# A change to a kernel

A Trainium2 kernel in Tile. Each change is traced through the code before it is run; then its result is given, and at the end why.

## The inputs

From the reference program:

~~~python
D_MODEL = 1024
BATCH = 1
SEQ = 256
DEPTH = 2
CHUNK = 64
MEM_LEN = 256
QBLOCK = 128
EPS = 1e-6
DIFF_HEADS = 4
DIFF_DK = 64
DIFF_DV = 2 * DIFF_DK
DIFF_SCALE = DIFF_DK ** -0.5
MLA_HEADS = 4
MLA_NOPE = 128
MLA_ROPE = 64
MLA_DV = 128
MLA_Q_LORA = 256
MLA_KV_LORA = 128
MLA_SCALE = (MLA_NOPE + MLA_ROPE) ** -0.5
ROPE_BASE = 10000.0
EVEN_SPLITS = (DIFF_HEADS * 2 * DIFF_DK, DIFF_HEADS * 2 * DIFF_DK, DIFF_HEADS * DIFF_DV, MLA_Q_LORA, MLA_KV_LORA, MLA_ROPE)
EVEN_IN = sum(EVEN_SPLITS)
EVEN_MIX = DIFF_HEADS * DIFF_DV + MLA_HEADS * MLA_DV
SB_HEADS = 16
SB_DH = 64
SB_WIDTH = SB_HEADS * SB_DH
SB_SCALE = SB_DH ** -0.5
XA_HEADS = 4
XA_DH = D_MODEL // XA_HEADS
D_FF = 4 * D_MODEL
N_EVEN = (DEPTH + 1) // 2
N_ODD = DEPTH // 2
kernel_name = 'chunk_causal_hybrid_diff_mla_stickbreak'
_drawn_inputs = setup_inputs
def setup_inputs(seed: int = 0) -> dict:
    key = jax.random.key(seed)
    ks = iter(jax.random.split(key, 40))
    def nrm(shape, scale):
        return jax.random.normal(next(ks), shape, jnp.float32) * scale
    def gain(shape):
        return 1.0 + nrm(shape, 0.02)
    L, E, O, D = DEPTH, N_EVEN, N_ODD, D_MODEL
    return {
        'x': nrm((BATCH, SEQ, D), 1.0),
        'mem': nrm((BATCH, MEM_LEN, D), 1.0),
        'ev_norm': gain((E, D)),
        'ev_w_in': nrm((E, D, EVEN_IN), D ** -0.5),
        'diff_lq1': nrm((E, DIFF_DK), 0.1),
        'diff_lk1': nrm((E, DIFF_DK), 0.1),
        'diff_lq2': nrm((E, DIFF_DK), 0.1),
        'diff_lk2': nrm((E, DIFF_DK), 0.1),
        'diff_subln': gain((E, DIFF_DV)),
        'mla_g_cq': gain((E, MLA_Q_LORA)),
        'mla_w_uq': nrm((E, MLA_Q_LORA, MLA_HEADS * (MLA_NOPE + MLA_ROPE)), MLA_Q_LORA ** -0.5),
        'mla_g_ckv': gain((E, MLA_KV_LORA)),
        'mla_w_ukv': nrm((E, MLA_KV_LORA, MLA_HEADS * (MLA_NOPE + MLA_DV)), MLA_KV_LORA ** -0.5),
        'ev_w_out': nrm((E, EVEN_MIX, D), EVEN_MIX ** -0.5),
        'od_norm': gain((O, D)),
        'sb_w_in': nrm((O, D, 3 * SB_WIDTH), D ** -0.5),
        'sb_w_out': nrm((O, SB_WIDTH, D), SB_WIDTH ** -0.5),
        'xa_norm': gain((L, D)),
        'xa_mem_norm': gain((L, D)),
        'xa_wq': nrm((L, D, D), D ** -0.5),
        'xa_wkv': nrm((L, D, 2 * D), D ** -0.5),
        'xa_wo': nrm((L, D, D), D ** -0.5),
        'mlp_norm': gain((L, D)),
        'mlp_w1': nrm((L, D, D_FF), D ** -0.5),
        'mlp_w2': nrm((L, D_FF, D), D_FF ** -0.5),
        'final_norm': gain((D,)),
    }
def setup_inputs(seed=0):
    import zlib
    import numpy as np
    out = dict(_drawn_inputs(seed))
    spreads = {}
    factors = {'ev_norm': 2.723,
     'diff_lk1': 3.028,
     'diff_lq2': 3.193,
     'diff_subln': 4.658,
     'mla_g_cq': 8.0,
     'mla_g_ckv': 8.0,
     'od_norm': 6.231,
     'xa_norm': 8.0,
     'xa_mem_norm': 8.0,
     'final_norm': 2.793}
    for name, (base, spread) in spreads.items():
        noise = np.random.default_rng([zlib.crc32(name.encode()), seed]).standard_normal(out[name].shape)
        drawn = base * np.exp(spread * noise) if base else spread * noise
        out[name] = __import__('jax').numpy.asarray(drawn.astype(out[name].dtype))
    for name, factor in factors.items():
        out[name] = (out[name] * factor).astype(out[name].dtype)
    return out
~~~

## The kernel

This version passes the check below. Parts that the changes do not touch are left out, as marked.

~~~python
from contextlib import ExitStack
import numpy as np
import concourse.bass as bass
import concourse.tile as tile
from concourse import mybir
from concourse._compat import with_exitstack
F32 = mybir.dt.float32
F32R = mybir.dt.float32r
AF = mybir.ActivationFunctionType
ALU = mybir.AluOpType
AX = mybir.AxisListType
P = 128
T = 256
D = 1024
KT = D // P
EPS = 1e-6
NEG = -1.0e30
LAMBDA_INIT = 0.8 - 0.6
MLA_SCALE = 192.0 ** -0.5
C_ID, C_PERM, C_ONE = 0, 128, 256
C_COS, C_SIN = 384, 640
C_ALIBI = 896
C_MLA = 1920
C_SB = 2176
C_SCAN = 2304
C_END = 3072
G_EV, G_XA, G_MLP, G_OD, G_FIN, G_MEM = 0, (8, 32), (16, 40), 24, 48, (56, 64)
G_SUB, G_CQ, G_CKV = 72, 73, 75
G_END = 76
class Norm:
    def __init__(self, kb, gain, split=True):
        self.kb, self.gain = kb, gain
        if split:
            self.hi = kb.act.tile([P, KT, T], F32R, name="act_hi", tag="act")
            self.lo = kb.act.tile([P, KT, T], F32R, name="act_lo", tag="act")
        self.acc = kb.k1.tile([P, T], F32, name="acc", tag="k1")
        self.first = True
        self.split = split
    def part(self, src, kt):
        kb = self.kb
        nc = kb.nc
        g = kb.gains[:, self.gain + kt:self.gain + kt + 1]
        if self.split:
            nc.scalar.activation(out=self.hi[:, kt, :], in_=src, func=AF.Copy, scale=g)
            nc.vector.scalar_tensor_tensor(out=self.lo[:, kt, :], in0=src, scalar=g,
                                           in1=self.hi[:, kt, :].bitcast(F32),
                                           op0=ALU.mult, op1=ALU.subtract)
        if self.first:
            nc.scalar.activation(out=self.acc, in_=src, func=AF.Square)
            self.first = False
        else:
            sq = kb.k1.tile([P, T], F32, name="sq", tag="k1")
            nc.scalar.activation(out=sq, in_=src, func=AF.Square)
            nc.gpsimd.tensor_tensor(out=self.acc, in0=self.acc, in1=sq, op=ALU.add)
    def finish(self, out=None):
        return self.kb.rsqrt_mean([self.acc], D, out=out)
class Builder:
    def __init__(self, ctx, tc, aps, out):
        self.tc, self.nc, self.aps, self.out = tc, tc.nc, aps, out
        pool = lambda name, bufs, **kw: ctx.enter_context(tc.tile_pool(name=name, bufs=bufs, **kw))
        self.const = pool("const", 1)
        self.raw = pool("raw", 5)
        self.whp = pool("whp", 5)
        self.wlp = pool("wlp", 5)
        self.act = pool("act", 9)
        self.k1 = pool("k1", 6)
        self.k2 = pool("k2", 10)
        self.k4 = pool("k4", 5)
        self.rt = pool("rt", 3)
        self.tiny = pool("tiny", 16)
        self.mm = pool("mm", 2, space=bass.MemoryType.PSUM)
        self.big = pool("big", 2, space=bass.MemoryType.PSUM)
        self.sm = pool("sm", 2, space=bass.MemoryType.PSUM)
    def t1(self, name):
        return self.k1.tile([P, T], F32, name=name, tag="k1")
    def t2(self, name, dt=F32):
        return self.k2.tile([P, 2, T], dt, name=name, tag="k2")
    def t4(self, name):
        return self.k4.tile([P, 4, T], F32, name=name, tag="k4")
    def tn(self, name):
        return self.tiny.tile([P, 8], F32, name=name, tag="tiny")
    def ps_mm(self):
        return self.mm.tile([P, 2, T], F32, name="ps_mm", tag="mm")
    def ps_sm(self):
        return self.sm.tile([P, 2, T], F32, name="ps_sm", tag="sm")
    def ps_big(self):
        return self.big.tile([P, 2, 512], F32, name="ps_big", tag="big")
    def unit(self, name, i, width=1024):
        nc = self.nc
        raw = self.raw.tile([P, 1024], F32, name="raw", tag="raw")[:, :width]
        wh = self.whp.tile([P, 1024], F32R, name="wh", tag="wh")[:, :width]
        wl = self.wlp.tile([P, 1024], F32R, name="wl", tag="wl")[:, :width]
        nc.sync.dma_start(out=raw, in_=self.aps[name][i])
        nc.scalar.copy(out=wh, in_=raw)
        nc.vector.tensor_tensor(out=wl, in0=raw, in1=wh.bitcast(F32), op=ALU.subtract)
        return wh, wl
    def passes(self, out, pairs, start=True, stop=True, **kw):
        n = len(pairs)
        for i, ((lh, ll), (rh, rl)) in enumerate(pairs):
            mm = self.nc.tensor.matmul
            mm(out, lhsT=lh, rhs=rh, start=start and i == 0, stop=False, **kw)
            mm(out, lhsT=lh, rhs=rl, start=False, stop=False, **kw)
            mm(out, lhsT=ll, rhs=rh, start=False, stop=stop and i == n - 1, **kw)
    def split_into(self, hi, lo, src):
        self.nc.scalar.copy(out=hi, in_=src)
        self.nc.vector.tensor_tensor(out=lo, in0=src, in1=hi.bitcast(F32), op=ALU.subtract)
    def rsqrt_mean(self, accs, n, out=None, w=T):
        nc = self.nc
        full = w == T
        ps = self.sm.tile([P, 512], F32, name="ps_sum", tag="sm")
        k = len(accs)
        for i, a in enumerate(accs):
            nc.tensor.matmul(ps[:, 0:w], lhsT=self.ones, rhs=a, start=i == 0, stop=i == k - 1)
        if full:
            for tt in range(2):
                for i, a in enumerate(accs):
                    nc.tensor.matmul(ps[:, w + tt:w + tt + 1], lhsT=a[:, tt * P:(tt + 1) * P],
                                     rhs=self.ones[:, 0:1], start=i == 0, stop=i == k - 1)
            w += 2
        if out is not None:
            r = out
        elif full:
            r = self.rt.tile([P, 258], F32, name="r", tag="rt")
        else:
            r = self.k2.tile([P, 512], F32, name="r", tag="k2")
        ms = self.k2.tile([P, 512], F32, name="ms", tag="k2")[:, :w]
        y = self.k2.tile([P, 512], F32, name="y", tag="k2")[:, :w]
        nc.vector.tensor_scalar(out=ms, in0=ps[:, 0:w], scalar1=1.0 / n, scalar2=EPS,
                                op0=ALU.mult, op1=ALU.add)
        nc.scalar.activation(out=y, in_=ms, func=AF.Ln)
        nc.scalar.activation(out=y, in_=y, func=AF.Exp, scale=-0.5)
        nc.vector.tensor_tensor(out=ms, in0=ms, in1=y, op=ALU.mult)
        nc.vector.tensor_tensor(out=ms, in0=ms, in1=y, op=ALU.mult)
        nc.vector.tensor_scalar(out=ms, in0=ms, scalar1=-0.5, scalar2=1.5, op0=ALU.mult, op1=ALU.add)
        nc.vector.tensor_tensor(out=r[:, 0:w], in0=y, in1=ms, op=ALU.mult)
        return r
    def bc2(self, r):
        return r[:, None, 0:T].broadcast_to([P, 2, T])
    def proj_t(self, units, n, ps, i):
        wh, wl = units
        self.passes(ps[:, i, :], [((wh[:, kt * P:(kt + 1) * P], wl[:, kt * P:(kt + 1) * P]),
                                   (n.hi[:, kt, :], n.lo[:, kt, :])) for kt in range(KT)])
    def proj_pair(self, name, i, n):
        ps = self.ps_mm()
        for k in range(2):
            self.proj_t(self.unit(name, i + k), n, ps, k)
        return ps
    def proj_nat(self, name, i, n):
        ps = self.ps_mm()
        halves = [self.unit(name, i), self.unit(name, i + 1)]
        for tt in range(2):
            pairs = []
            for kt in range(KT):
                wh, wl = halves[kt // 4]
                s = slice((kt % 4) * T, (kt % 4 + 1) * T)
                ts = slice(tt * P, (tt + 1) * P)
                pairs.append(((n.hi[:, kt, ts], n.lo[:, kt, ts]), (wh[:, s], wl[:, s])))
            self.passes(ps[:, tt, :], pairs)
        return ps
    def evac_nat(self, dst, ps, r):
        for tt in range(2):
            self.nc.scalar.activation(out=dst[:, tt, :], in_=ps[:, tt, :], func=AF.Copy,
                                      scale=r[:, T + tt:T + tt + 1])
    def out_proj(self, name, o, nxt):
        for nt in range(KT):
            u = self.unit(name, nt)
            ps = self.ps_mm()
            self.proj_t(u, o, ps, 0)
            h = self.hT[:, nt, :]
            self.nc.vector.tensor_tensor(out=h, in0=ps[:, 0, :], in1=h, op=ALU.add)
            nxt.part(h, nt)
    def mem_start(self, l):
        raws = []
        for i in range(2):
            m = self.raw.tile([P, 1024], F32, name="raw", tag="raw")
            self.nc.sync.dma_start(out=m, in_=self.aps["memT"][i])
            raws.append(m)
        if l == 0:
            self.mem_norm = [Norm(self, G_MEM[0]), None]
        else:
            self.mem_norm[1] = Norm(self, G_MEM[1]) if False else self.split_only(G_MEM[1])
        n = self.mem_norm[l]
        for kt in range(KT):
            src = raws[kt // 4][:, (kt % 4) * T:(kt % 4 + 1) * T]
            if l == 0:
                n.part(src, kt)
            else:
                self.split_part(n, src, kt)
        if l == 0:
            self.rm = self.const.tile([P, 258], F32, name="rm")
            n.finish(out=self.rm)
        self.kT[l] = self.act.tile([P, KT, T], F32, name="kT", tag="act")
        self.vN[l] = self.act.tile([P, 2, D], F32, name="vN", tag="act")
        self.kv_todo[l] = list(range(8))
    def split_only(self, gain):
        n = Norm.__new__(Norm)
        n.kb, n.gain = self, gain
        n.hi = self.act.tile([P, KT, T], F32R, name="act_hi", tag="act")
        n.lo = self.act.tile([P, KT, T], F32R, name="act_lo", tag="act")
        return n
    def split_part(self, n, src, kt):
        g = self.gains[:, n.gain + kt:n.gain + kt + 1]
        self.nc.scalar.activation(out=n.hi[:, kt, :], in_=src, func=AF.Copy, scale=g)
        self.nc.vector.scalar_tensor_tensor(out=n.lo[:, kt, :], in0=src, scalar=g,
                                            in1=n.hi[:, kt, :].bitcast(F32),
                                            op0=ALU.mult, op1=ALU.subtract)
    def fill(self, l, count):
        nc = self.nc
        for _ in range(count):
            if not self.kv_todo[l]:
                return
            i = self.kv_todo[l].pop(0)
            n = self.mem_norm[l]
            if i < 4:
                ps = self.proj_pair("xkv%d" % l, 2 * i, n)
                nc.vector.tensor_tensor(out=self.kT[l][:, 2 * i:2 * i + 2, :], in0=ps,
                                        in1=self.bc2(self.rm), op=ALU.mult)
            else:
                ps = self.proj_nat("xkv%d" % l, 2 * i, n)
                c = (i - 4) * T
                self.evac_nat(self.vN[l][:, :, c:c + T], ps, self.rm)
    def transposes(self, p2):
        nc = self.nc
        ps = self.ps_big()
        for hh in range(2):
            for b in range(3):
                nc.tensor.transpose(out=ps[:, hh, b * P:(b + 1) * P],
                                    in_=p2[:, hh, b * P:(b + 1) * P], identity=self.ident)
        pT = self.k4.tile([P, 2, 384], F32, name="pT", tag="k4")
        nc.scalar.copy(out=pT, in_=ps[:, :, 0:384])
        return pT
    def pv(self, out, pT, v0, v1):
        nc = self.nc
        nc.tensor.matmul(out, lhsT=v0, rhs=pT[:, 0:T], start=True, stop=False)
        nc.tensor.matmul(out[:, P:T], lhsT=v1, rhs=pT[:, T:384], start=False, stop=True)
    def softmax_rows(self, ps, tabs, scale, normalise):
        nc = self.nc
        lg = self.k4.tile([P, 2, 384], F32, name="lg", tag="k4")
        mx, nm, sums, inv = self.tn("mx"), self.tn("nm"), self.tn("sums"), self.tn("inv")
# ... lines 240 to 262 left out
    def scores(self, ps, hh, parts):
        n = len(parts)
        for tt, (a, b, s) in enumerate(((0, 128, 128), (128, 384, 256))):
            for i, (q, k) in enumerate(parts):
                self.nc.tensor.matmul(ps[:, hh, a:b], lhsT=q[:, tt * P:(tt + 1) * P], rhs=k[:, 0:s],
                                      start=i == 0, stop=i == n - 1)
    def rope(self, dst, x, w):
        nc = self.nc
        ps = self.ps_sm()
        nc.tensor.matmul(ps[:, 0:w, :], lhsT=self.perm, rhs=x[:, 0:w, :], start=True, stop=True)
        z = self.t2("rope_z")
        cos = self.cos[:, None, :].broadcast_to([P, w, T])
        sin = self.sin[:, None, :].broadcast_to([P, w, T])
        nc.vector.tensor_tensor(out=z[:, 0:w, :], in0=ps[:, 0:w, :], in1=sin, op=ALU.mult)
        nc.vector.tensor_tensor(out=x[:, 0:w, :], in0=x[:, 0:w, :], in1=cos, op=ALU.mult)
        for rows in dst:
            rs = slice(*rows[0])
            nc.vector.tensor_tensor(out=rows[1], in0=x[rs, 0:w, :], in1=z[rs, 0:w, :], op=ALU.add)
    def mixer0(self, n, nxt):
        nc = self.nc
        ps_cq = self.proj_pair("w_in0", 0, n)
        ps_kv = self.proj_pair("w_in0", 2, n)
        r = n.finish()
        cq = self.t2("cq")
        nc.vector.tensor_tensor(out=cq, in0=ps_cq, in1=self.bc2(r), op=ALU.mult)
        ckr = self.t2("ckr")
        nc.vector.tensor_tensor(out=ckr, in0=ps_kv, in1=self.bc2(r), op=ALU.mult)
        def latent(x, w, gain):
            hi, lo = self.t2("lat_hi", F32R), self.t2("lat_lo", F32R)
            sq = self.t2("lat_sq")
            nc.scalar.activation(out=sq[:, 0:w, :], in_=x[:, 0:w, :], func=AF.Square)
            for i in range(w):
                g = self.gains[:, gain + i:gain + i + 1]
                nc.scalar.activation(out=hi[:, i, :], in_=x[:, i, :], func=AF.Copy, scale=g)
                nc.vector.scalar_tensor_tensor(out=lo[:, i, :], in0=x[:, i, :], scalar=g,
                                               in1=hi[:, i, :].bitcast(F32),
                                               op0=ALU.mult, op1=ALU.subtract)
            return hi, lo, self.rsqrt_mean([sq[:, i, :] for i in range(w)], P * w)
        ch, cl, r_ckv = latent(ckr, 1, G_CKV)
        qh, ql, r_cq = latent(cq, 2, G_CQ)
        uh, ul = self.unit("w_ukv", 0)
        kn = self.t4("kn")
        for pr in range(2):
            ps = self.ps_mm()
            for i in range(2):
                s = slice((2 * pr + i) * P, (2 * pr + i + 1) * P)
                self.passes(ps[:, i, :], [((uh[:, s], ul[:, s]), (ch[:, 0, :], cl[:, 0, :]))])
            nc.vector.tensor_tensor(out=kn[:, 2 * pr:2 * pr + 2, :], in0=ps, in1=self.bc2(r_ckv),
                                    op=ALU.mult)
        vb = self.k4.tile([P, 2, 512], F32, name="vb", tag="k4")
        for tt in range(2):
            ps = self.mm.tile([P, 512], F32, name="ps_vb", tag="mm")
            ts = slice(tt * P, (tt + 1) * P)
            self.passes(ps, [((ch[:, 0, ts], cl[:, 0, ts]), (uh[:, 512:1024], ul[:, 512:1024]))])
            nc.scalar.activation(out=vb[:, tt, :], in_=ps, func=AF.Copy,
                                 scale=r_ckv[:, T + tt:T + tt + 1])
        uh, ul = self.unit("w_uqn", 0)
        qn = self.t4("qn")
        for pr in range(2):
            ps = self.ps_mm()
            for i in range(2):
                pairs = []
                for k in range(2):
                    s = slice(k * 512 + (2 * pr + i) * P, k * 512 + (2 * pr + i + 1) * P)
                    pairs.append(((uh[:, s], ul[:, s]), (qh[:, k, :], ql[:, k, :])))
                self.passes(ps[:, i, :], pairs)
            nc.vector.tensor_tensor(out=qn[:, 2 * pr:2 * pr + 2, :], in0=ps, in1=self.bc2(r_cq),
                                    op=ALU.mult)
        uh, ul = self.unit("w_uqr", 0, 512)
        ps = self.ps_mm()
        for i in range(2):
            pairs = []
            for k in range(2):
                s = slice(k * 256 + i * P, k * 256 + (i + 1) * P)
                pairs.append(((uh[:, s], ul[:, s]), (qh[:, k, :], ql[:, k, :])))
            self.passes(ps[:, i, :], pairs)
        qx = self.t2("qx")
        nc.vector.tensor_tensor(out=qx, in0=ps, in1=self.bc2(r_cq), op=ALU.mult)
        qr = self.t4("qr")
        nc.gpsimd.memset(qr, 0.0)
        self.rope([((0, 64), qr[0:64, 0::2, :]), ((64, 128), qr[64:128, 1::2, :])], qx, 2)
        kr = self.t1("kr")
        self.rope([((0, 128), kr[:, None, :])], ckr[:, 1:2, :], 1)
        oh = self.act.tile([P, KT, T], F32R, name="act_hi", tag="act")
        ol = self.act.tile([P, KT, T], F32R, name="act_lo", tag="act")
        def mla_pair(pr):
            ps = self.ps_big()
            for hh in range(2):
                h = 2 * pr + hh
                self.scores(ps, hh, [(qn[:, h, :], kn[:, h, :]), (qr[:, h, :], kr)])
            p2, _ = self.softmax_rows(ps, (self.mla_mask, self.mla_mask), MLA_SCALE, True)
            pT = self.transposes(p2)
            po = self.ps_sm()
            for hh in range(2):
                c = slice((2 * pr + hh) * P, (2 * pr + hh + 1) * P)
                self.pv(po[:, hh, :], pT[:, hh, :], vb[:, 0, c], vb[:, 1, c])
            k = 4 + 2 * pr
            self.split_into(oh[:, k:k + 2, :], ol[:, k:k + 2, :], po)
        def diff_proj(pr):
            ps = self.proj_nat("w_in0", 4 + 6 * pr, n)
            av = self.t2("av")
            self.evac_nat(av, ps, r)
            ps = self.proj_pair("w_in0", 6 + 6 * pr, n)
            q = self.t2("dq")
            nc.vector.scalar_tensor_tensor(out=q, in0=ps, scalar=0.125, in1=self.bc2(r),
                                           op0=ALU.mult, op1=ALU.mult)
            ps = self.proj_pair("w_in0", 8 + 6 * pr, n)
            k = self.t2("dk")
            nc.vector.tensor_tensor(out=k, in0=ps, in1=self.bc2(r), op=ALU.mult)
            return q, k, av
        def diff_pair(pr, q, k, av):
            pd = self.k4.tile([P, 2, 384], F32, name="pd", tag="k4")
            for hd in range(2):
                h = 2 * pr + hd
                ps = self.ps_big()
                for half in range(2):
                    rs = slice(64 * half, 64 * half + 64)
                    self.scores(ps, half, [(q[rs, hd, :], k[rs, hd, :])])
                tab = self.alibi[:, h * T:(h + 1) * T]
                e, inv = self.softmax_rows(ps, (tab, tab), 1.0, False)
                c2 = self.tn("c2")
                nc.vector.tensor_scalar(out=c2[:, 0:2], in0=inv[:, 2:4], scalar1=self.neglam,
                                        scalar2=None, op0=ALU.mult)
                for tt, (a, b) in enumerate(((0, 128), (128, 384))):
                    nc.vector.tensor_scalar(out=e[:, 1, a:b], in0=e[:, 1, a:b],
                                            scalar1=c2[:, tt:tt + 1], scalar2=None, op0=ALU.mult)
                    nc.vector.scalar_tensor_tensor(out=pd[:, hd, a:b], in0=e[:, 0, a:b],
                                                   scalar=inv[:, tt:tt + 1], in1=e[:, 1, a:b],
                                                   op0=ALU.mult, op1=ALU.add)
            pT = self.transposes(pd)
            po = self.ps_sm()
            for hd in range(2):
                c = slice(hd * P, (hd + 1) * P)
                self.pv(po[:, hd, :], pT[:, hd, :], av[:, 0, c], av[:, 1, c])
            o = self.t2("do")
            nc.scalar.copy(out=o, in_=po)
            sq = self.t2("dsq")
            nc.scalar.activation(out=sq, in_=po, func=AF.Square)
            rs = self.rsqrt_mean([sq.rearrange("p a b -> p (a b)")], P, w=512)
            nc.vector.scalar_tensor_tensor(out=o, in0=o, scalar=self.gsub,
                                           in1=rs.rearrange("p (a b) -> p a b", a=2),
                                           op0=ALU.mult, op1=ALU.mult)
            self.split_into(oh[:, 2 * pr:2 * pr + 2, :], ol[:, 2 * pr:2 * pr + 2, :], o)
        d0 = diff_proj(0)
        mla_pair(0)
        mla_pair(1)
        diff_pair(0, *d0)
        d1 = diff_proj(1)
        diff_pair(1, *d1)
        self.fill(0, 8)
        o = Norm.__new__(Norm)
        o.hi, o.lo = oh, ol
        self.out_proj("w_out0", o, nxt)
    def mixer1(self, n, nxt):
        nc = self.nc
        o = Norm.__new__(Norm)
        o.hi = self.act.tile([P, KT, T], F32R, name="act_hi", tag="act")
        o.lo = self.act.tile([P, KT, T], F32R, name="act_lo", tag="act")
        r = None
        for g in range(4):
            ps = self.proj_pair("w_in1", 6 * g, n)
            if r is None:
                r = n.finish()
            q = self.t2("sq_q")
            nc.vector.tensor_tensor(out=q, in0=ps, in1=self.bc2(r), op=ALU.mult)
            ps = self.proj_pair("w_in1", 6 * g + 2, n)
            k = self.t2("sq_k")
            nc.vector.tensor_tensor(out=k, in0=ps, in1=self.bc2(r), op=ALU.mult)
            ps = self.proj_nat("w_in1", 6 * g + 4, n)
            v = self.t2("sq_v")
            self.evac_nat(v, ps, r)
            for pp in range(2):
                ps = self.ps_big()
                for tt, (a, b, s) in enumerate(((0, 128, 128), (128, 384, 256))):
                    for hh in range(2):
                        rs = slice(64 * hh, 64 * hh + 64)
                        nc.tensor.matmul(ps[:, hh, a:b], lhsT=q[rs, pp, tt * P:(tt + 1) * P],
                                         rhs=k[rs, pp, 0:s], start=True, stop=True)
                diag = ps[:, :, 0:384].rearrange("p h (b c) -> p h b c", b=3)[:, :, 0::2, :]
                nc.vector.tensor_tensor(out=diag, in0=diag, op=ALU.add,
                                        in1=self.sb_mask[:, None, None, :].broadcast_to([P, 2, 2, P]))
                beta = self.k4.tile([P, 2, 384], F32, name="beta", tag="k4")
                keep = self.k4.tile([P, 2, 384], F32, name="keep", tag="k4")
                nc.scalar.activation(out=keep, in_=ps[:, :, 0:384], func=AF.Sigmoid, scale=-0.125)
                nc.scalar.activation(out=beta, in_=ps[:, :, 0:384], func=AF.Sigmoid, scale=0.125)
                c = self.k4.tile([P, 2, 384], F32, name="sfx", tag="k4")
                nc.vector.tensor_tensor_scan(out=c.rearrange("p a b -> p (a b)")[:, ::-1],
                                             data0=keep.rearrange("p a b -> p (a b)")[:, ::-1],
                                             data1=self.scan1, initial=1.0, op0=ALU.mult, op1=ALU.add)
                for a, b in ((0, 127), (128, 383)):
                    nc.vector.tensor_tensor(out=beta[:, :, a:b], in0=beta[:, :, a:b],
                                            in1=c[:, :, a + 1:b + 1], op=ALU.mult)
                    nc.gpsimd.memset(beta[:, :, b:b + 1], 0.0)
                pT = self.transposes(beta)
                po = self.sm.tile([P, T], F32, name="ps_o", tag="sm")
                for blk, (a, b, t0) in enumerate(((0, 256, 0), (256, 384, 128))):
                    for hh in range(2):
                        rs = slice(64 * hh, 64 * hh + 64)
                        cs = slice((2 * pp + hh) * 64, (2 * pp + hh) * 64 + 64)
                        nc.tensor.matmul(po[rs, t0:T], lhsT=v[:, blk, cs], rhs=pT[:, hh, a:b],
                                         start=blk == 0, stop=blk == 1)
                kt = 2 * g + pp
                self.split_into(o.hi[:, kt, :], o.lo[:, kt, :], po)
        self.fill(1, 8)
        self.out_proj("w_out1", o, nxt)
    def cross(self, l, n, nxt):
        nc = self.nc
        o = Norm.__new__(Norm)
        o.hi = self.act.tile([P, KT, T], F32R, name="act_hi", tag="act")
        o.lo = self.act.tile([P, KT, T], F32R, name="act_lo", tag="act")
        kT, vN = self.kT[l], self.vN[l]
        sc = self.tn("sc")
        first = True
        for pr in range(2):
            ps = self.ps_big().rearrange("p a (b c) -> p a b c", b=2)
            for hh in range(2):
                h = 2 * pr + hh
                pq = self.proj_pair("wq%d" % l, 2 * h, n)
                q = self.t2("xq")
                nc.scalar.copy(out=q, in_=pq)
                for tt in range(2):
                    for i in range(2):
                        nc.tensor.matmul(ps[:, hh, tt, :], lhsT=q[:, i, tt * P:(tt + 1) * P],
                                         rhs=kT[:, 2 * h + i, :], start=i == 0, stop=i == 1)
            if first:
                r = n.finish()
                nc.vector.tensor_scalar(out=sc[:, 0:2], in0=r[:, T:T + 2], scalar1=1.0 / 16.0,
                                        scalar2=None, op0=ALU.mult)
                first = False
            nm, sums, inv = self.tn("nm"), self.tn("sums"), self.tn("inv")
            nc.vector.tensor_reduce(out=nm[:, 0:4].rearrange("p (a b) -> p a b", a=2), in_=ps,
                                    axis=AX.X, op=ALU.max, negate=True)
            nc.vector.tensor_tensor(out=nm[:, 0:4].rearrange("p (a b) -> p a b", a=2),
                                    in0=nm[:, 0:4].rearrange("p (a b) -> p a b", a=2),
                                    in1=sc[:, None, 0:2].broadcast_to([P, 2, 2]), op=ALU.mult)
            e = self.k4.tile([P, 2, 2, T], F32, name="xe", tag="k4")
            for hh in range(2):
                for tt in range(2):
                    c = 2 * hh + tt
                    nc.scalar.activation(out=e[:, hh, tt, :], in_=ps[:, hh, tt, :], func=AF.Exp,
                                         bias=nm[:, c:c + 1], scale=sc[:, tt:tt + 1],
                                         accum_out=sums[:, c:c + 1])
# ... lines 505 to 517 left out
            pT = self.k4.tile([P, 2, 2, T], F32, name="xpT", tag="k4")
# ... lines 519 to 530 left out
    def mlp(self, l, n, nxt):
        nc = self.nc
        accs = None
        fs = []
        TAIL = 4
        def w2_part(j, u, nts):
            wh, wl = u
            fh, fl = fs[j // 2]
            i = j % 2
            for nt in nts:
                s = slice(nt * P, (nt + 1) * P)
                out = accs[nt // 4][:, nt % 4, :]
                self.passes(out, [((wh[:, s], wl[:, s]), (fh[:, i, :], fl[:, i, :]))],
                            start=j == 0 and nt % 2 == 0, stop=j == 31, skip_group_check=True)
        r2 = None
        tail = []
        for j in range(17):
            if j < 16:
                ps = self.proj_pair("w1_%d" % l, 2 * j, n)
                m = self.t2("m")
                nc.scalar.activation(out=m, in_=ps, func=AF.Relu)
                fh, fl = self.t2("fh", F32R), self.t2("fl", F32R)
                nc.scalar.activation(out=fh, in_=m, func=AF.Square)
                nc.vector.tensor_tensor(out=m, in0=m, in1=m, op=ALU.mult)
                nc.vector.tensor_tensor(out=fl, in0=m, in1=fh.bitcast(F32), op=ALU.subtract)
                fs.append((fh, fl))
            if j == 0:
                r = n.finish()
                r2 = self.rt.tile([P, 258], F32, name="r", tag="rt")
                nc.vector.tensor_tensor(out=r2[:, 0:T], in0=r[:, 0:T], in1=r[:, 0:T], op=ALU.mult)
                continue
            if accs is None:
                accs = [self.big.tile([P, 4, T], F32, name="ps_acc", tag="big") for _ in range(2)]
            for k in (2 * j - 2, 2 * j - 1):
                u = self.unit("w2_%d" % l, k)
                if k < 32 - TAIL:
                    w2_part(k, u, range(8))
                else:
                    tail.append((k, u))
        for pr in range(4):
            for k, u in tail:
                w2_part(k, u, (2 * pr, 2 * pr + 1))
            t = self.t2("dh")
            nc.vector.tensor_tensor(out=t, in0=accs[pr // 2][:, 2 * (pr % 2):2 * (pr % 2) + 2, :],
                                    in1=self.bc2(r2), op=ALU.mult)
            h = self.hT[:, 2 * pr:2 * pr + 2, :]
            nc.vector.tensor_tensor(out=h, in0=h, in1=t, op=ALU.add)
            for i in range(2):
                nxt.part(self.hT[:, 2 * pr + i, :], 2 * pr + i)
    def build(self):
        nc = self.nc
        self.kT, self.vN, self.kv_todo = {}, {}, {}
        self.hT = self.const.tile([P, KT, T], F32, name="hT")
        self.gains = self.const.tile([P, G_END], F32, name="gains")
        nc.sync.dma_start(out=self.gains, in_=self.aps["gains"])
        for i in range(4):
            nc.sync.dma_start(out=self.hT[:, 2 * i:2 * i + 2, :], in_=self.aps["xT"][i])
        n = Norm(self, G_EV)
        for kt in range(KT):
            n.part(self.hT[:, kt, :], kt)
        cst = self.const.tile([P, C_END], F32, name="cst")
        nc.gpsimd.dma_start(out=cst, in_=self.aps["cst"])
        col = lambda a, w: cst[:, a:a + w]
        self.ident, self.perm, self.ones = col(C_ID, P), col(C_PERM, P), col(C_ONE, P)
        self.cos, self.sin = col(C_COS, T), col(C_SIN, T)
        self.alibi, self.mla_mask = col(C_ALIBI, 4 * T), col(C_MLA, T)
        self.sb_mask, self.scan1 = col(C_SB, P), col(C_SCAN, 768)
        lqk = self.const.tile([P, 4, 64], F32, name="lqk")
        nc.gpsimd.dma_start(out=lqk, in_=self.aps["lam"])
        lam = self.const.tile([P, 4], F32, name="lam")
        prod = self.t1("prod")[:, 0:P].rearrange("p (a b) -> p a b", a=2)
        nc.vector.tensor_tensor(out=prod, in0=lqk[:, 0::2, :], in1=lqk[:, 1::2, :], op=ALU.mult)
        nc.vector.tensor_reduce(out=lam[:, 0:2], in_=prod, axis=AX.X, op=ALU.add)
        nc.scalar.activation(out=lam[:, 0:2], in_=lam[:, 0:2], func=AF.Exp)
        nc.vector.tensor_tensor(out=lam[:, 2:3], in0=lam[:, 0:1], in1=lam[:, 1:2], op=ALU.subtract)
        nc.vector.tensor_scalar(out=lam[:, 2:3], in0=lam[:, 2:3], scalar1=LAMBDA_INIT, scalar2=-1.0,
                                op0=ALU.add, op1=ALU.mult)
        self.neglam = lam[:, 2:3]
        gsub = self.const.tile([P, 1], F32, name="gsub")
        nc.vector.tensor_scalar(out=gsub, in0=self.gains[:, G_SUB:G_SUB + 1],
                                scalar1=1.0 - LAMBDA_INIT, scalar2=None, op0=ALU.mult)
        self.gsub = gsub
        self.mem_start(0)
        xa = Norm(self, G_XA[0])
        self.mixer0(n, xa)
        ml = Norm(self, G_MLP[0])
        self.cross(0, xa, ml)
        od = Norm(self, G_OD)
        self.mlp(0, ml, od)
        self.mem_start(1)
        xa = Norm(self, G_XA[1])
        self.mixer1(od, xa)
        ml = Norm(self, G_MLP[1])
        self.cross(1, xa, ml)
        fin = Norm(self, G_FIN, split=False)
        self.mlp(1, ml, fin)
        r = fin.finish()
        ov = self.out.rearrange("(k p) t -> p k t", p=P)
        for kt in range(KT):
            y = self.t1("y_out")
            nc.vector.scalar_tensor_tensor(out=y, in0=self.hT[:, kt, :],
                                           scalar=self.gains[:, G_FIN + kt:G_FIN + kt + 1],
                                           in1=r[:, 0:T], op0=ALU.mult, op1=ALU.mult)
            nc.sync.dma_start(out=ov[:, kt, :], in_=y)
@with_exitstack
def trunk_kernel(ctx: ExitStack, tc: tile.TileContext, aps, out):
    Builder(ctx, tc, aps, out).build()
def _kt_by_cols(w, cols):
    k, n = w.shape
    a = w.reshape(k // P, P, n // cols, cols).transpose(2, 1, 0, 3)
    return np.ascontiguousarray(a).reshape(n // cols, P, (k // P) * cols)
def _t_units(w):
    return _kt_by_cols(w, P)
def _nat_units(w):
    n = w.shape[1]
    a = w.reshape(2, 4, P, n // T, T).transpose(3, 0, 2, 1, 4)
    return np.ascontiguousarray(a).reshape(n // T * 2, P, 1024)
def _row_units(w):
    return np.ascontiguousarray(w).reshape(w.shape[0] // P, P, w.shape[1])
# ... lines 650 to 692 left out
    aq, ak, av = w[:, 0:512], w[:, 512:1024], w[:, 1024:1536]
    cq, ckv, kr = w[:, 1536:1792], w[:, 1792:1920], w[:, 1920:1984]
    parts = [_t_units(cq), _t_units(ckv), _t_units(np.concatenate([kr, kr], 1))]
    for pr in range(2):
# ... lines 697 to 721 left out
def kernel(**inputs):
# ... lines 723 to 727 left out
    for name, a in host.items():
        arrays["in_" + name] = a
        aps[name] = nc.dram_tensor("in_" + name, a.shape, mybir.dt.from_np(a.dtype),
                                   kind="ExternalInput").ap()
    out = nc.dram_tensor("out_T", (D, T), F32, kind="ExternalOutput").ap()
# ... lines 733 to 737 left out
~~~

## The check

Each version is built for the chip and then run in the instruction-level simulator with its race detector on. The run must end, and the outputs must be finite and agree with the reference within bounds. A version can fail by a data race, a semaphore race, a deadlock, NaN or inf, wrong values, a read of memory that it has not written, or a refusal by the build. The simulator fills memory that was never written with NaN and refuses most reads of bytes that still belong to an earlier tile. Tile gives a tile its slot at its first write; tiles of one tag take their slots in the order in which the code first writes them, while other ready work may be reordered; a deadlock over slots is found when the kernel is built.

## Change 1, to the kernel above

~~~diff
--- before.py
+++ after.py
@@ -27,43 +27,59 @@
 G_EV, G_XA, G_MLP, G_OD, G_FIN, G_MEM = 0, (8, 32), (16, 40), 24, 48, (56, 64)
 G_SUB, G_CQ, G_CKV = 72, 73, 75
 G_END = 76
-class Norm:
-    def __init__(self, kb, gain, split=True):
-        self.kb, self.gain = kb, gain
-        if split:
-            self.hi = kb.act.tile([P, KT, T], F32R, name="act_hi", tag="act")
-            self.lo = kb.act.tile([P, KT, T], F32R, name="act_lo", tag="act")
-        self.acc = kb.k1.tile([P, T], F32, name="acc", tag="k1")
-        self.first = True
-        self.split = split
+class Split:
+    def __init__(self, kb):
+        self.hi = kb.act.tile([P, KT, T], F32R, name="act_hi", tag="act")
+        self.lo = kb.act.tile([P, KT, T], F32R, name="act_lo", tag="act")
+class Norm(Split):
+    def __init__(self, kb, gain, sums=True):
+        super().__init__(kb)
+        self.kb, self.gain, self.sums, self.acc = kb, gain, sums, None
     def part(self, src, kt):
+        nc = self.kb.nc
+        g = self.kb.gains[:, self.gain + kt:self.gain + kt + 1]
+        nc.scalar.activation(out=self.hi[:, kt, :], in_=src, func=AF.Copy, scale=g)
+        nc.vector.scalar_tensor_tensor(out=self.lo[:, kt, :], in0=src, scalar=g,
+                                       in1=self.hi[:, kt, :].bitcast(F32),
+                                       op0=ALU.mult, op1=ALU.subtract)
+        if self.sums:
+            self.square(src)
+    def square(self, src):
         kb = self.kb
         nc = kb.nc
-        g = kb.gains[:, self.gain + kt:self.gain + kt + 1]
-        if self.split:
-            nc.scalar.activation(out=self.hi[:, kt, :], in_=src, func=AF.Copy, scale=g)
-            nc.vector.scalar_tensor_tensor(out=self.lo[:, kt, :], in0=src, scalar=g,
-                                           in1=self.hi[:, kt, :].bitcast(F32),
-                                           op0=ALU.mult, op1=ALU.subtract)
-        if self.first:
-            nc.scalar.activation(out=self.acc, in_=src, func=AF.Square)
-            self.first = False
+        sq = kb.t1("sq")
+        nc.scalar.activation(out=sq, in_=src, func=AF.Square)
+        if self.acc is None:
+            self.acc = sq
         else:
-            sq = kb.k1.tile([P, T], F32, name="sq", tag="k1")
-            nc.scalar.activation(out=sq, in_=src, func=AF.Square)
             nc.gpsimd.tensor_tensor(out=self.acc, in0=self.acc, in1=sq, op=ALU.add)
     def finish(self, out=None):
         return self.kb.rsqrt_mean([self.acc], D, out=out)
+class Final:
+    def __init__(self, kb):
+        self.kb = kb
+        self.y = kb.act.tile([P, KT, T], F32, name="y", tag="act")
+        self.sqs = []
+    def part(self, src, kt):
+        nc = self.kb.nc
+        sq = self.kb.t1("sqf")
+        nc.scalar.activation(out=sq, in_=src, func=AF.Square)
+        if kt == 0:
+            self.ps = self.kb.sm.tile([P, 512], F32, name="ps_sum", tag="sm")
+        nc.tensor.matmul(self.ps[:, 0:T], lhsT=self.kb.ones, rhs=sq, start=kt == 0, stop=kt == KT - 1)
+        nc.gpsimd.tensor_scalar(out=self.y[:, kt, :], in0=src,
+                                scalar1=self.kb.gains[:, G_FIN + kt:G_FIN + kt + 1], scalar2=0.0,
+                                op0=ALU.mult, op1=ALU.add)
 class Builder:
     def __init__(self, ctx, tc, aps, out):
         self.tc, self.nc, self.aps, self.out = tc, tc.nc, aps, out
         pool = lambda name, bufs, **kw: ctx.enter_context(tc.tile_pool(name=name, bufs=bufs, **kw))
         self.const = pool("const", 1)
-        self.raw = pool("raw", 5)
-        self.whp = pool("whp", 5)
-        self.wlp = pool("wlp", 5)
-        self.act = pool("act", 9)
-        self.k1 = pool("k1", 6)
+        self.raw = pool("raw", 4)
+        self.whp = pool("whp", 4)
+        self.wlp = pool("wlp", 4)
+        self.act = pool("act", 10)
+        self.k1 = pool("k1", 10)
         self.k2 = pool("k2", 10)
         self.k4 = pool("k4", 5)
         self.rt = pool("rt", 3)
@@ -75,8 +91,6 @@
         return self.k1.tile([P, T], F32, name=name, tag="k1")
     def t2(self, name, dt=F32):
         return self.k2.tile([P, 2, T], dt, name=name, tag="k2")
-    def t4(self, name):
-        return self.k4.tile([P, 4, T], F32, name=name, tag="k4")
     def tn(self, name):
         return self.tiny.tile([P, 8], F32, name=name, tag="tiny")
     def ps_mm(self):
@@ -116,11 +130,14 @@
                 for i, a in enumerate(accs):
                     nc.tensor.matmul(ps[:, w + tt:w + tt + 1], lhsT=a[:, tt * P:(tt + 1) * P],
                                      rhs=self.ones[:, 0:1], start=i == 0, stop=i == k - 1)
-            w += 2
+        return self.rsqrt_of(ps, n, w, full, out)
+    def rsqrt_of(self, ps, n, w, full, out=None, nat=True):
+        nc = self.nc
         if out is not None:
-            r = out
+            r, w = out, T + 2
         elif full:
             r = self.rt.tile([P, 258], F32, name="r", tag="rt")
+            w = T + 2 if nat else T
         else:
             r = self.k2.tile([P, 512], F32, name="r", tag="k2")
         ms = self.k2.tile([P, 512], F32, name="ms", tag="k2")[:, :w]
@@ -175,35 +192,15 @@
             m = self.raw.tile([P, 1024], F32, name="raw", tag="raw")
             self.nc.sync.dma_start(out=m, in_=self.aps["memT"][i])
             raws.append(m)
-        if l == 0:
-            self.mem_norm = [Norm(self, G_MEM[0]), None]
-        else:
-            self.mem_norm[1] = Norm(self, G_MEM[1]) if False else self.split_only(G_MEM[1])
-        n = self.mem_norm[l]
+        n = self.mem_norm[l] = Norm(self, G_MEM[l], sums=l == 0)
         for kt in range(KT):
-            src = raws[kt // 4][:, (kt % 4) * T:(kt % 4 + 1) * T]
-            if l == 0:
-                n.part(src, kt)
-            else:
-                self.split_part(n, src, kt)
+            n.part(raws[kt // 4][:, (kt % 4) * T:(kt % 4 + 1) * T], kt)
         if l == 0:
             self.rm = self.const.tile([P, 258], F32, name="rm")
             n.finish(out=self.rm)
         self.kT[l] = self.act.tile([P, KT, T], F32, name="kT", tag="act")
         self.vN[l] = self.act.tile([P, 2, D], F32, name="vN", tag="act")
         self.kv_todo[l] = list(range(8))
-    def split_only(self, gain):
-        n = Norm.__new__(Norm)
-        n.kb, n.gain = self, gain
-        n.hi = self.act.tile([P, KT, T], F32R, name="act_hi", tag="act")
-        n.lo = self.act.tile([P, KT, T], F32R, name="act_lo", tag="act")
-        return n
-    def split_part(self, n, src, kt):
-        g = self.gains[:, n.gain + kt:n.gain + kt + 1]
-        self.nc.scalar.activation(out=n.hi[:, kt, :], in_=src, func=AF.Copy, scale=g)
-        self.nc.vector.scalar_tensor_tensor(out=n.lo[:, kt, :], in0=src, scalar=g,
-                                            in1=n.hi[:, kt, :].bitcast(F32),
-                                            op0=ALU.mult, op1=ALU.subtract)
     def fill(self, l, count):
         nc = self.nc
         for _ in range(count):
@@ -282,7 +279,7 @@
         nc = self.nc
         ps_cq = self.proj_pair("w_in0", 0, n)
         ps_kv = self.proj_pair("w_in0", 2, n)
-        r = n.finish()
+        r = self.rsqrt_mean(self.x_sq, D)
         cq = self.t2("cq")
         nc.vector.tensor_tensor(out=cq, in0=ps_cq, in1=self.bc2(r), op=ALU.mult)
         ckr = self.t2("ckr")
@@ -300,8 +297,24 @@
             return hi, lo, self.rsqrt_mean([sq[:, i, :] for i in range(w)], P * w)
         ch, cl, r_ckv = latent(ckr, 1, G_CKV)
         qh, ql, r_cq = latent(cq, 2, G_CQ)
+        def diff_proj(pr):
+            ps = self.proj_nat("w_in0", 4 + 6 * pr, n)
+            av = self.t2("av")
+            self.evac_nat(av, ps, r)
+            ps = self.proj_pair("w_in0", 6 + 6 * pr, n)
+            q = self.t2("dq")
+            nc.vector.scalar_tensor_tensor(out=q, in0=ps, scalar=0.125, in1=self.bc2(r),
+                                           op0=ALU.mult, op1=ALU.mult)
+            ps = self.proj_pair("w_in0", 8 + 6 * pr, n)
+            k = self.t2("dk")
+            nc.vector.tensor_tensor(out=k, in0=ps, in1=self.bc2(r), op=ALU.mult)
+            return q, k, av
+        d0 = diff_proj(0)
         uh, ul = self.unit("w_ukv", 0)
-        kn = self.t4("kn")
+        qk = self.act.tile([P, KT, T], F32, name="mla_qk", tag="act")
+        qn, kn = qk[:, 0:4, :], qk[:, 4:8, :]
+        qv = self.act.tile([P, KT, T], F32, name="mla_qv", tag="act")
+        qr, vb = qv[:, 0:4, :], qv[:, 4:8, :].rearrange("p (a b) c -> p a (b c)", a=2)
         for pr in range(2):
             ps = self.ps_mm()
             for i in range(2):
@@ -309,7 +322,6 @@
                 self.passes(ps[:, i, :], [((uh[:, s], ul[:, s]), (ch[:, 0, :], cl[:, 0, :]))])
             nc.vector.tensor_tensor(out=kn[:, 2 * pr:2 * pr + 2, :], in0=ps, in1=self.bc2(r_ckv),
                                     op=ALU.mult)
-        vb = self.k4.tile([P, 2, 512], F32, name="vb", tag="k4")
         for tt in range(2):
             ps = self.mm.tile([P, 512], F32, name="ps_vb", tag="mm")
             ts = slice(tt * P, (tt + 1) * P)
@@ -317,7 +329,6 @@
             nc.scalar.activation(out=vb[:, tt, :], in_=ps, func=AF.Copy,
                                  scale=r_ckv[:, T + tt:T + tt + 1])
         uh, ul = self.unit("w_uqn", 0)
-        qn = self.t4("qn")
         for pr in range(2):
             ps = self.ps_mm()
             for i in range(2):
@@ -338,13 +349,14 @@
             self.passes(ps[:, i, :], pairs)
         qx = self.t2("qx")
         nc.vector.tensor_tensor(out=qx, in0=ps, in1=self.bc2(r_cq), op=ALU.mult)
-        qr = self.t4("qr")
         nc.gpsimd.memset(qr, 0.0)
         self.rope([((0, 64), qr[0:64, 0::2, :]), ((64, 128), qr[64:128, 1::2, :])], qx, 2)
         kr = self.t1("kr")
         self.rope([((0, 128), kr[:, None, :])], ckr[:, 1:2, :], 1)
-        oh = self.act.tile([P, KT, T], F32R, name="act_hi", tag="act")
-        ol = self.act.tile([P, KT, T], F32R, name="act_lo", tag="act")
+        d1 = diff_proj(1)
+        self.mem_start(0)
+        o_all = Split(self)
+        oh, ol = o_all.hi, o_all.lo
         def mla_pair(pr):
             ps = self.ps_big()
             for hh in range(2):
@@ -358,18 +370,6 @@
                 self.pv(po[:, hh, :], pT[:, hh, :], vb[:, 0, c], vb[:, 1, c])
             k = 4 + 2 * pr
             self.split_into(oh[:, k:k + 2, :], ol[:, k:k + 2, :], po)
-        def diff_proj(pr):
-            ps = self.proj_nat("w_in0", 4 + 6 * pr, n)
-            av = self.t2("av")
-            self.evac_nat(av, ps, r)
-            ps = self.proj_pair("w_in0", 6 + 6 * pr, n)
-            q = self.t2("dq")
-            nc.vector.scalar_tensor_tensor(out=q, in0=ps, scalar=0.125, in1=self.bc2(r),
-                                           op0=ALU.mult, op1=ALU.mult)
-            ps = self.proj_pair("w_in0", 8 + 6 * pr, n)
-            k = self.t2("dk")
-            nc.vector.tensor_tensor(out=k, in0=ps, in1=self.bc2(r), op=ALU.mult)
-            return q, k, av
         def diff_pair(pr, q, k, av):
             pd = self.k4.tile([P, 2, 384], F32, name="pd", tag="k4")
             for hd in range(2):
@@ -403,21 +403,15 @@
                                            in1=rs.rearrange("p (a b) -> p a b", a=2),
                                            op0=ALU.mult, op1=ALU.mult)
             self.split_into(oh[:, 2 * pr:2 * pr + 2, :], ol[:, 2 * pr:2 * pr + 2, :], o)
-        d0 = diff_proj(0)
+        diff_pair(0, *d0)
         mla_pair(0)
+        diff_pair(1, *d1)
         mla_pair(1)
-        diff_pair(0, *d0)
-        d1 = diff_proj(1)
-        diff_pair(1, *d1)
         self.fill(0, 8)
-        o = Norm.__new__(Norm)
-        o.hi, o.lo = oh, ol
-        self.out_proj("w_out0", o, nxt)
+        self.out_proj("w_out0", o_all, nxt)
     def mixer1(self, n, nxt):
         nc = self.nc
-        o = Norm.__new__(Norm)
-        o.hi = self.act.tile([P, KT, T], F32R, name="act_hi", tag="act")
-        o.lo = self.act.tile([P, KT, T], F32R, name="act_lo", tag="act")
+        o = Split(self)
         r = None
         for g in range(4):
             ps = self.proj_pair("w_in1", 6 * g, n)
@@ -467,9 +461,7 @@
         self.out_proj("w_out1", o, nxt)
     def cross(self, l, n, nxt):
         nc = self.nc
-        o = Norm.__new__(Norm)
-        o.hi = self.act.tile([P, KT, T], F32R, name="act_hi", tag="act")
-        o.lo = self.act.tile([P, KT, T], F32R, name="act_lo", tag="act")
+        o = Split(self)
         kT, vN = self.kT[l], self.vN[l]
         sc = self.tn("sc")
         first = True
@@ -489,6 +481,8 @@
                 nc.vector.tensor_scalar(out=sc[:, 0:2], in0=r[:, T:T + 2], scalar1=1.0 / 16.0,
                                         scalar2=None, op0=ALU.mult)
                 first = False
+            if l == 0:
+                self.fill(1, 2)
             nm, sums, inv = self.tn("nm"), self.tn("sums"), self.tn("inv")
             nc.vector.tensor_reduce(out=nm[:, 0:4].rearrange("p (a b) -> p a b", a=2), in_=ps,
                                     axis=AX.X, op=ALU.max, negate=True)
@@ -579,15 +573,21 @@
                 nxt.part(self.hT[:, 2 * pr + i, :], 2 * pr + i)
     def build(self):
         nc = self.nc
-        self.kT, self.vN, self.kv_todo = {}, {}, {}
+        self.kT, self.vN, self.kv_todo, self.mem_norm = {}, {}, {}, {}
         self.hT = self.const.tile([P, KT, T], F32, name="hT")
         self.gains = self.const.tile([P, G_END], F32, name="gains")
+        nc.scalar.preload_act_table_set("natural_log_exp_and_others")
         nc.sync.dma_start(out=self.gains, in_=self.aps["gains"])
         for i in range(4):
             nc.sync.dma_start(out=self.hT[:, 2 * i:2 * i + 2, :], in_=self.aps["xT"][i])
-        n = Norm(self, G_EV)
+        n = Norm(self, G_EV, sums=False)
         for kt in range(KT):
             n.part(self.hT[:, kt, :], kt)
+        self.x_sq = []
+        for kt in range(KT):
+            sq = self.t1("sq")
+            nc.scalar.activation(out=sq, in_=self.hT[:, kt, :], func=AF.Square)
+            self.x_sq.append(sq)
         cst = self.const.tile([P, C_END], F32, name="cst")
         nc.gpsimd.dma_start(out=cst, in_=self.aps["cst"])
         col = lambda a, w: cst[:, a:a + w]
@@ -610,28 +610,27 @@
         nc.vector.tensor_scalar(out=gsub, in0=self.gains[:, G_SUB:G_SUB + 1],
                                 scalar1=1.0 - LAMBDA_INIT, scalar2=None, op0=ALU.mult)
         self.gsub = gsub
-        self.mem_start(0)
         xa = Norm(self, G_XA[0])
         self.mixer0(n, xa)
+        self.mem_start(1)
         ml = Norm(self, G_MLP[0])
         self.cross(0, xa, ml)
         od = Norm(self, G_OD)
         self.mlp(0, ml, od)
-        self.mem_start(1)
         xa = Norm(self, G_XA[1])
         self.mixer1(od, xa)
         ml = Norm(self, G_MLP[1])
         self.cross(1, xa, ml)
-        fin = Norm(self, G_FIN, split=False)
+        fin = Final(self)
         self.mlp(1, ml, fin)
-        r = fin.finish()
+        r = self.rsqrt_of(fin.ps, D, T, True, nat=False)
         ov = self.out.rearrange("(k p) t -> p k t", p=P)
-        for kt in range(KT):
-            y = self.t1("y_out")
-            nc.vector.scalar_tensor_tensor(out=y, in0=self.hT[:, kt, :],
-                                           scalar=self.gains[:, G_FIN + kt:G_FIN + kt + 1],
-                                           in1=r[:, 0:T], op0=ALU.mult, op1=ALU.mult)
-            nc.sync.dma_start(out=ov[:, kt, :], in_=y)
+        rb = r[:, None, 0:T].broadcast_to([P, 2, T])
+        for i, (eng, dma) in enumerate(((nc.vector, nc.sync), (nc.vector, nc.scalar),
+                                        (nc.vector, nc.sync), (nc.gpsimd, nc.gpsimd))):
+            y = fin.y[:, 2 * i:2 * i + 2, :]
+            eng.tensor_tensor(out=y, in0=y, in1=rb, op=ALU.mult)
+            dma.dma_start(out=ov[:, 2 * i:2 * i + 2, :], in_=y)
 @with_exitstack
 def trunk_kernel(ctx: ExitStack, tc: tile.TileContext, aps, out):
     Builder(ctx, tc, aps, out).build()
~~~

### Trace

1. The hunks, in order.
- `Norm` is split into `Split` (hi/lo, tag act) and `Norm(Split)`, whose `acc` becomes the first `sq` tile (tag k1).
- `Final` is new: `y` (tag act), `sqf` tiles (k1), `ps` (tag sm), a PE sum and a gpsimd `tensor_scalar`.
- Pools: raw, whp and wlp go 5 to 4, act 9 to 10, k1 6 to 10. `t4` is removed.
- `rsqrt_mean` hands its tail to `rsqrt_of`, with width from `out`, `full`, `nat`.
- `mem_start` uses one `Norm` for both layers; `mem_norm` becomes a dict.
- `mixer0`: `r` comes from `self.x_sq`; `diff_proj` runs earlier; qn/kn and qr/vb become halves of two act tiles; `mem_start(0)` moves inside; the pairs are reordered.
- `mixer1` and `cross` use `Split`; cross 0 gains `self.fill(1, 2)` twice.
- `build`: table preload, `x_sq` list, `mem_start(1)` before cross 0, and an output stage with three DMA issuers.

2. Space. Before, in KiB per partition: raw/whp/wlp 15 x 4 = 60, act 9 x 8 = 72, k1 6, k2 20, k4 20, total 178. After: 12 x 4 = 48, act 80, k1 10, k2 20, k4 20, total 178. The largest k4 tile is still 4096 bytes, by `xe` ([P,2,2,T]). const, rt and tiny are unchanged, so the growth is zero bytes.

3. Can the act tag run out? First writes in code order: n.hi/lo (2), qk, qv (4), mem0 hi/lo (6), oh/ol (8), then kT0 and vN0 in `self.fill(0, 8)` (10). That is 10 even if nothing had been released. The next are xa.hi/lo in `out_proj`; n ended with `d1 = diff_proj(1)`, qk/qv with `mla_pair(1)`, mem0 with the fill. None of those readers depends on xa.
Cross 0: xa 2, kT0, vN0, mem1 2, kT1 (items 0 to 3 write only kT) and o 2 make 9. ml.hi/lo come in `out_proj`, after xa, kT0 and vN0 have had their last readers: 7 live.
Mlp 0: ml 2, mem1 2, kT1, od 2 = 7. Mixer 1: od 2, o 2, mem1 2, kT1, vN1 = 8, then xa after od and mem1 are read. Mlp 1: ml 2 and `fin.y`. No cycle.

4. Can four weight slots lock up? `proj_nat` holds 2. In `mlp`, j=15 first finishes `proj_pair` units 30 and 31, then appends k=28 and 29; j=16 has no projection and appends k=30 and 31. Four wh and four wl stay live through `for pr in range(4)`. Does that loop ask for a fifth unit? It calls `w2_part`, vector work and `nxt.part`, none of which calls `unit`. It fits exactly. Raw tiles are released after the subtraction; `mem_start` holds two, whose readers need only mem hi/lo slots, free by step 3.

5. k1 with 10 slots: x_sq takes 8, `prod` the ninth. The next is `kr`, after `r = self.rsqrt_mean(self.x_sq, D)` has read all eight; `mem_start(0)` then holds acc plus rotating `sq`. If the PE were slow, the ninth and tenth would merely wait for matmuls that depend only on `cst` and the squares. `Final` rotates `sqf`, each freed by its matmul.

6. k2 with 10 slots, now that `diff_proj(0)` precedes the up-projections. At the second latent: cq, ckr, ch, cl, qh, ql, sq, ms, y = 9. At d0: ckr, ch, cl, qh, ql, av, dq, dk = 8. qx follows, with ch/cl ending at `ps_vb`; the rope_z tiles follow with qh/ql ended. At d1, six persistent plus the dying ckr. mem0's ms/y make 8. In `diff_pair(0)`, `do`, `dsq`, `r`, `ms`, `y` join d1's three: 8, and d0's av is released by `pv`, which precedes `do`. No cycle.

7. rt has 3: r, r_ckv, r_cq. Does `mem_start(0)` need a fourth while r lives? `n.finish(out=self.rm)` uses the const tile. The next rt tile is in cross 0, after all three are read.

8. Width in `rsqrt_of`. Full and default `nat` give w = 258: the main matmul writes columns 0:256 and the loop writes 256 and 257, with w still 256 there. `out` given: also 258, and `rm` is always computed with full width. w=512 leaves `full` false and w unchanged. Final: `nat=False` gives w = 256, matching `self.ps[:, 0:T]`; `rb` reads only `r[:, 0:T]`. Nothing unwritten is read. `evac_nat` reads r columns 256 and 257, written.

9. Groups in the x_sq sum: eight matmuls with start on i=0 into 0:256, then eight into column 256, then eight into 257. The Trainium skill's PSUM page says a first_mm clears bits, not data, over the bank; each group is complete before the next start, so finished sums survive. The mean is the same sum of eight squares, taken before any update to hT.

10. `Final` accumulates across the mlp tail. kt=0 starts, kt=7 stops; between them come w2 matmuls with `start=j == 0 and ...`, and j is 28 to 31, so no start; they also write the big pool, another bank. Is the sm slot wanted by anyone meanwhile? The only sm user in `mlp` is `n.finish()` at j=0. The result is closed before `rsqrt_of`.

11. qk and qv views. qn = 0:4, kn = 4:8, disjoint. vb is `[:, 4:8, :]` regrouped as a=2, b=2, giving [P,2,512] with contiguous rows. qr is zeroed by `nc.gpsimd.memset(qr, 0.0)` over its four heads; rope then fills heads 0,2 on partitions 0:64 and 1,3 on 64:128. The scores read only written bytes, and the memset cannot reach vb's half.

12. Memory work. mem_norm[0], rm, kT[0] exist before `self.fill(0, 8)`. `mem_start(1)` precedes cross 0, whose fills pop items 0,1 then 2,3; mixer 1 pops 4 to 7 and returns. rm is const and outlives both. For l=1 `sums` is False, and `finish` is not called on it; nor on n of mixer 0. Each fill in cross takes two mm tiles after pq has been copied, so both mm slots turn over.

13. Legality. The gpsimd `tensor_scalar` and `tensor_tensor` have only SBUF operands (hT, gains, y, r); the Trainium skill's PSUM page bars GpSimd only from PSUM. One pointer scalar and one fp32 immediate are used. `Final` computes h*g+0, then y*r, the old product reordered. The output DMAs move disjoint pairs of kt with equal dtype, each after its own multiply. Waits follow from tile accesses. The preload names a set holding Exp and Ln, which the skill's ScalarE page lists; that the builder accepts this call is not shown.

14. Left-out lines include part of `softmax_rows`, `cross` and `kernel`. Whether one calls the removed `t4` cannot be seen; every printed use is gone.

15. Weighing. No step found a fault. The riskiest new access is the held four-unit mlp tail on four slots, closed by the tail loop calling no `unit`; next is `Final.ps`, closed by its separate bank and by `w = T + 2 if nat else T`. The residue is the preload call and the unseen lines. The forecast is that the version passes.

Verdict before the run: it passes the check (chance of passing: 86 in 100).

### Result

The version passed the check.

## Why change 1 passed

A near version deadlocked:

~~~text
DeadlockException: Deadlock detected!
Tile pd_906 (needed by I-930, InstTensorScalarPtr from kernel.py::391) is waiting for a slot of tag 'k4' of pool 'k4' (bufs=5); all of that tag's slots are held by kn_553, lg_912, qn_587, qr_637, vb_570.
Tile ps_mm_1290 (needed by I-1297, InstMatmult from kernel.py::117) is waiting for a slot of tag 'mm' of pool 'mm' (bufs=2); all of that tag's slots are held by ps_mm_1166, ps_mm_1228.
Tile wh_1416 (needed by I-1419, InstTensorCopy from kernel.py::110) is waiting for a slot of tag 'wh' (without tag= or offset=, a tile's tag is its name) of pool 'whp' (bufs=4); all of that tag's slots are held by wh_1292, wh_1322, wh_1354, wh_1384.
[cut]
~~~

From that version to this one:

~~~diff
--- before.py
+++ after.py
@@ -92,6 +92,4 @@
     def t2(self, name, dt=F32):
         return self.k2.tile([P, 2, T], dt, name=name, tag="k2")
-    def t4(self, name):
-        return self.k4.tile([P, 4, T], F32, name=name, tag="k4")
     def tn(self, name):
         return self.tiny.tile([P, 8], F32, name=name, tag="tiny")
@@ -314,5 +312,8 @@
         d0 = diff_proj(0)
         uh, ul = self.unit("w_ukv", 0)
-        kn = self.t4("kn")
+        qk = self.act.tile([P, KT, T], F32, name="mla_qk", tag="act")
+        qn, kn = qk[:, 0:4, :], qk[:, 4:8, :]
+        qv = self.act.tile([P, KT, T], F32, name="mla_qv", tag="act")
+        qr, vb = qv[:, 0:4, :], qv[:, 4:8, :].rearrange("p (a b) c -> p a (b c)", a=2)
         for pr in range(2):
             ps = self.ps_mm()
@@ -322,5 +323,4 @@
             nc.vector.tensor_tensor(out=kn[:, 2 * pr:2 * pr + 2, :], in0=ps, in1=self.bc2(r_ckv),
                                     op=ALU.mult)
-        vb = self.k4.tile([P, 2, 512], F32, name="vb", tag="k4")
         for tt in range(2):
             ps = self.mm.tile([P, 512], F32, name="ps_vb", tag="mm")
@@ -330,5 +330,4 @@
                                  scale=r_ckv[:, T + tt:T + tt + 1])
         uh, ul = self.unit("w_uqn", 0)
-        qn = self.t4("qn")
         for pr in range(2):
             ps = self.ps_mm()
@@ -351,5 +350,4 @@
         qx = self.t2("qx")
         nc.vector.tensor_tensor(out=qx, in0=ps, in1=self.bc2(r_cq), op=ALU.mult)
-        qr = self.t4("qr")
         nc.gpsimd.memset(qr, 0.0)
         self.rope([((0, 64), qr[0:64, 0::2, :]), ((64, 128), qr[64:128, 1::2, :])], qx, 2)
~~~

The weakest place was tag `k4`, with five slots, once `diff_pair(0, *d0)` was moved ahead of `mla_pair(0)`. In the near version `kn`, `vb`, `qn` and `qr` were k4 tiles read until `mla_pair(1)`. The message names those four plus `lg_912` as holders while `pd_906` waits. The writer of `pd` reads `e[:, 0, a:b]` and `e[:, 1, a:b]`, which likely lie in `lg` (`softmax_rows` is partly left out). So `lg` cannot leave before `pd` has a slot, and the other four wait for MLA work placed behind. The mm and wh waits in the message are likely consequences.

The lines `qk = self.act.tile(...)` and `qv = self.act.tile(...)` move all four into two act tiles. The printed k4 users in the mixer are then `lg`, `pd` and `pT`. Act pays two slots and still fits: n 2, qk/qv 2, mem0 2, oh/ol 2, kT0/vN0 2, exactly ten.

The original kernel also kept the four in k4, but ran both MLA pairs before `diff_pair(0, *d0)`. There `transposes` reads `p2` into PSUM before `pT` is written, so one free slot likely sufficed. The deciding rule, that a first write needs a free slot of its tag, comes from the message and the stated checker rules.

On a chip. No chip run of this version is shown, and a pass in the simulator leaves that open.

The trace in hindsight. Step 3 decided most: its count of ten act tiles closes the cost of moving qn, kn, qr and vb. No step counted k4 slots; step 2 gives only the k4 tile size, and step 11 checks the views without asking why they left k4. The real risk was therefore closed only in part, and step 15 ranked the mlp tail first instead.
Step 5 is false at "the ninth and tenth would merely wait for matmuls": k1 has ten slots, eight squares plus `prod` and `kr` make ten, so the eleventh is the first that can wait.
Step 4 is false at "whose readers need only mem hi/lo slots": for layer 0 `square(src)` also reads the raw tiles and writes `sq` tiles of tag k1, whose slots step 5 covers. Step 13 is false at "the old product reordered": the old line also multiplied by the gain first and by `r` second, so only the `+ 0.0` is new.
The pass settles the doubts in steps 13 and 14, on the preload call and `t4`, for the build and simulator.

To carry over. When a change moves work that needs two scratch tiles at once ahead of the last readers of long-lived tiles in the same tag, recount that tag's slots at the new point, and count the tag that receives any tiles moved out.
